# A change to a kernel

A Trainium2 kernel in Tile for eight cores. Each change is traced through the code before it is run; then its result is given, and at the end why.

## The inputs

From the reference program:

~~~python
D_MODEL = 1024
BATCH = 1
SEQ = 1024
DEPTH = 1
N_HEADS = 8
N_KV_HEADS = 2
HEAD_DIM = 64
ATTN_WIDTH = N_HEADS * HEAD_DIM
KV_WIDTH = N_KV_HEADS * HEAD_DIM
WINDOW = 128
ATTN_BLOCK = 128
CONV_CH = 512
CONV_WIDTH = 31
Q_END = ATTN_WIDTH
K_END = Q_END + KV_WIDTH
V_END = K_END + KV_WIDTH
CONV_END = V_END + 2 * CONV_CH
IN_WIDTH = CONV_END + 2 * D_MODEL
N_EXPERTS = 32
TOP_K = 4
D_EXPERT = D_MODEL
SWIGLU_ALPHA = 1.702
SWIGLU_LIMIT = 7.0
MOE_BLOCK = 128
LN_EPS = 1e-5
DEEPNORM_ALPHA = (2 * DEPTH) ** 0.25
DEEPNORM_BETA = (8 * DEPTH) ** -0.25
kernel_name = "hybrid_swa_sink_conformer_moe_deepnorm"
~~~

The reference program's inputs, by name, type and shape, before any split over the cores:

~~~text
x: bfloat16 [1, 1024, 1024]
w_in: bfloat16 [1, 1024, 3840]
b_in: bfloat16 [1, 3840]
attn_sinks: bfloat16 [1, 8]
w_attn_br: bfloat16 [1, 512, 1024]
conv_w: bfloat16 [1, 31, 512]
conv_b: bfloat16 [1, 512]
conv_ln_g: bfloat16 [1, 512]
conv_ln_b: bfloat16 [1, 512]
w_conv_br: bfloat16 [1, 512, 1024]
b_conv_br: bfloat16 [1, 1024]
w_o: bfloat16 [1, 1024, 1024]
ln1_g: bfloat16 [1, 1024]
ln1_b: bfloat16 [1, 1024]
w_router: bfloat16 [1, 1024, 32]
b_router: bfloat16 [1, 32]
w_up: bfloat16 [1, 32, 1024, 2048]
b_up: bfloat16 [1, 32, 2048]
w_down: bfloat16 [1, 32, 1024, 1024]
b_down: bfloat16 [1, 32, 1024]
ln2_g: bfloat16 [1, 1024]
ln2_b: bfloat16 [1, 1024]
~~~

## The kernel

This version passes the check below.

~~~python
import contextlib
import numpy as np
import ml_dtypes
import concourse.bass as bass
from concourse import mybir
from concourse.dve_ops import TENSOR_ADD_SAT, TENSOR_MUL_SAT
BF = mybir.dt.bfloat16
F32 = mybir.dt.float32
I32 = mybir.dt.int32
ACT = mybir.ActivationFunctionType
ALU = mybir.AluOpType
AX = mybir.AxisListType
P = 128
NE = 4
NT = 3
CAPN = NT * P
ALPHA = 2.0 ** 0.25
EPS = 1e-5
GROUPS = [list(range(8))]
MESH = ("core_a", "core_b", "hbm")
def input_shard_spec():
    return {
        "w_up": (None, MESH, None, None),
        "b_up": (None, MESH, None),
        "w_down": (None, MESH, None, None),
    }
def _consts():
    bf = ml_dtypes.bfloat16
    ident = np.eye(P, dtype=np.float32)
    ones = np.ones((P, P), np.float32)
    mean = np.full((P, P), 1.0 / 512, np.float32)
    upper = np.triu(np.ones((P, P), np.float32), 1)
    iota = np.broadcast_to(np.arange(P, dtype=np.float32), (P, P))
    vst = np.zeros((P, 8, NE, 3), np.float32)
    vst[:, :, :, 0] = np.arange(8)[None, :, None]
    vst[:, :, :, 1] = np.arange(P)[:, None, None]
    a_hi = np.float32(bf(4 * ALPHA))
    resid = np.concatenate([ident * a_hi, ident * np.float32(4 * ALPHA - a_hi)], axis=1)
    cb = np.concatenate([ident, ones, mean, upper, iota, vst.reshape(P, -1), resid], axis=1).astype(bf)
    q = np.arange(P)[:, None]
    kj = np.arange(2 * P)[None, :]
    delta = q + P - kj
    band = (delta >= 0) & (delta < 128)
    masks = np.zeros((8, P, 2 * P), np.float32)
    flags = np.ones((8, P, 1), np.float32)
    for c in range(8):
        ok = band & ((c > 0) | (kj >= P))
        masks[c] = np.where(ok, 0.0, -1e30)
        flags[c] = float(c > 0)
    p = np.arange(P, dtype=np.float32)[:, None]
    cf = np.concatenate([ident, ones, p + 1024.0, 0 * p - 0.5], axis=1)
    return cb, masks.astype(bf), flags, cf
def kernel(tc, ins, outs):
    nc = tc.nc
    out = outs[0]
    x = ins["x"][0]
    w_in, b_in = ins["w_in"][0], ins["b_in"][0]
    cb_np, mask_np, flag_np, cf_np = _consts()
    cb_d = nc.inline_tensor(cb_np, "k_cb")
    mask_d = nc.inline_tensor(mask_np, "k_mask")
    flag_d = nc.inline_tensor(flag_np, "k_flag")
    cf_d = nc.inline_tensor(cf_np, "k_cf")
    h_all = nc.dram_tensor("h_all", [1024, 1024], BF)
    part = nc.dram_tensor("y_part", [1024 + P, 1024], BF)
    pid = nc.sync.partition_id()
    es = contextlib.ExitStack()
    with es:
        cpool = es.enter_context(tc.sbuf_pool(name="const", bufs=1))
        W = es.enter_context(tc.sbuf_pool(name="W", bufs=1))
        p1 = contextlib.ExitStack()
        ppool = p1.enter_context(tc.sbuf_pool(name="p1", bufs=1))
        dpool = p1.enter_context(tc.sbuf_pool(name="rot", bufs=2))
        ps = p1.enter_context(tc.psum_pool(name="ps1", bufs=2))
        xo = W.tile([P, 2, 1024], BF, name="xo", offset=40960)
        nc.sync.dma_start(out=xo[:, 1, :], in_=x[bass.ds(pid * P, P), :])
        cb = cpool.tile([P, 7 * P + 96], BF, name="cb")
        nc.sync.dma_start(out=cb[:], in_=cb_d[:, :])
        ident, ones = cb[:, 0:P], cb[:, P:2 * P]
        meanw, upper, iota = cb[:, 2 * P:3 * P], cb[:, 3 * P:4 * P], cb[:, 4 * P:5 * P]
        V = cb[:, 5 * P:5 * P + 96].rearrange("p (c e b) -> p c e b", e=NE, b=3)
        xres = cb[:, 5 * P + 96:7 * P + 96]
        nc.sync.dma_start(out=xo[:, 0, :], in_=x[bass.ds(((pid + 7) % 8) * P, P), :])
        def wtile(shape, off, name):
            return W.tile(shape, BF, name=name, offset=off)
        win_v = w_in.rearrange("(k p) f -> p k f", p=P)
        maskt = ppool.tile([P, 256], BF, name="maskt")
        flag = ppool.tile([P, 1], F32, name="flag")
        cwr = ppool.tile([31, 512], BF, name="cwr")
        nc.sync.dma_start(out=cwr[:], in_=ins["conv_w"][0])
        brow = ppool.tile([26, P], BF, name="brow")
        nc.sync.dma_start(out=brow[:], in_=b_in[512:3840].rearrange("(r c) -> r c", c=P))
        wc = wtile([P, 8, 1024], 49152, "wc")
        for f in (0, 512, 256, 768):
            nc.sync.dma_start(out=wc[:, :, f:f + 256], in_=win_v[:, :, 768 + f:768 + f + 256])
        nc.sync.dma_start(out=flag[:], in_=flag_d[bass.ds(pid, 1), :, :].rearrange("o p k -> p (o k)"))
        nc.sync.dma_start(out=maskt[:], in_=mask_d[bass.ds(pid, 1), :, :].rearrange("o p k -> p (o k)"))
        wqkv = wtile([P, 8, 768], 65536, "wqkv")
        for lo in (512, 0, 256):
            nc.sync.dma_start(out=wqkv[:, :, lo:lo + 256], in_=win_v[:, :, lo:lo + 256])
        wg = []
        for i in range(4):
            t = wtile([P, 8, 512], 77824 + 8192 * i, f"wg{i}")
            for lo in (0, 256):
                nc.sync.dma_start(out=t[:, :, lo:lo + 256], in_=win_v[:, :, 1792 + 512 * i + lo:1792 + 512 * i + lo + 256])
            wg.append(t)
        wab = wtile([P, 4, 1024], 110592, "wab")
        wa = ins["w_attn_br"][0]
        nc.sync.dma_start(out=wab[0:64], in_=wa[0:256, :].rearrange("(j d) f -> d j f", d=64))
        nc.sync.dma_start(out=wab[64:128], in_=wa[256:512, :].rearrange("(j d) f -> d j f", d=64))
        wcb = wtile([P, 4, 1024], 118784, "wcb")
        nc.sync.dma_start(out=wcb[:], in_=ins["w_conv_br"][0].rearrange("(k p) f -> p k f", p=P))
        wo = wtile([P, 8, 1024], 126976, "wo")
        wo_v = ins["w_o"][0].rearrange("(k p) f -> p k f", p=P)
        for hf in range(4):
            nc.sync.dma_start(out=wo[:, :, hf * 256:(hf + 1) * 256], in_=wo_v[:, :, hf * 256:(hf + 1) * 256])
        brow2 = ppool.tile([16, P], BF, name="brow2")
        nc.gpsimd.dma_start(out=brow2[0:4, 0:64], in_=b_in[0:256].rearrange("(r c) -> r c", c=64))
        nc.gpsimd.dma_start(out=brow2[0:4, 64:128], in_=b_in[256:512].rearrange("(r c) -> r c", c=64))
        for r0, nm, n in ((4, "conv_b", 4), (8, "conv_ln_g", 4), (12, "conv_ln_b", 4)):
            nc.gpsimd.dma_start(out=brow2[r0:r0 + n, :], in_=ins[nm][0].rearrange("(r c) -> r c", c=P))
        bvb = ppool.tile([P, P], BF, name="bvb")
        nc.gpsimd.dma_start(out=bvb[:], in_=b_in[640:768].partition_broadcast(P))
        sinkb = ppool.tile([P, 8], BF, name="sinkb")
        nc.gpsimd.dma_start(out=sinkb[:], in_=ins["attn_sinks"][0].partition_broadcast(P))
        bcb = ppool.tile([P, 1024], BF, name="bcb")
        nc.gpsimd.memset(bcb[:], 0.0)
        nc.gpsimd.dma_start(out=bcb[0:1, :], in_=ins["b_conv_br"][:, :])
        cfa = cpool.tile([P, 2 * P + 2], F32, name="cfa")
        nc.gpsimd.dma_start(out=cfa[:], in_=cf_d[:, :])
        idf, onef = cfa[:, 0:P], cfa[:, P:2 * P]
        cf, mhalf = cfa[:, 2 * P:2 * P + 1], cfa[:, 2 * P + 1:2 * P + 2]
        two = ppool.tile([P, P], BF, name="two")
        nc.gpsimd.memset(two[:], 2.0)
        lnp = {}
        def load_ln(nm):
            lnp[nm] = cpool.tile([P, 1024], BF, name=nm, tag=nm[-1])
            nc.gpsimd.dma_start(out=lnp[nm][:], in_=ins[nm][0].partition_broadcast(P))
        load_ln("ln1_g")
        load_ln("ln1_b")
        wr = ppool.tile([P, 8, 32], BF, name="wr")
        wrf = ppool.tile([P, 8, 32], F32, name="wrf")
        nc.gpsimd.dma_start(out=wr[:], in_=ins["w_router"][0].rearrange("(k p) e -> p k e", p=P))
        nc.gpsimd.tensor_copy(wrf[:], wr[:])
        brb = cpool.tile([P, 32], BF, name="brb")
        nc.gpsimd.dma_start(out=brb[:], in_=ins["b_router"][0].partition_broadcast(P))
        bdn = ppool.tile([32, 1024], BF, name="bdn")
        nc.gpsimd.dma_start(out=bdn[:], in_=ins["b_down"][0])
        bupr = cpool.tile([32, 256], BF, name="bupr")
        nc.gpsimd.dma_start(out=bupr[:], in_=ins["b_up"][0].rearrange("e (j c) -> (e j) c", c=256))
        xT = W.tile([P, 8, 256], BF, name="xT", offset=45056)
        for s in (1, 0):
            t_ = ps.tile([P, 8, P], BF, name="tpx", tag="tp")
            for k in range(8):
                nc.tensor.transpose(t_[:, k, :], xo[:, s, k * P:(k + 1) * P], ident)
            nc.scalar.copy(xT[:, :, s * P:(s + 1) * P], t_[:])
        cwT = ppool.tile([P, 4, 31], F32, name="cwT")
        t_ = ps.tile([P, 4, 32], BF, name="tpc", tag="tp")
        for c in range(4):
            nc.tensor.transpose(t_[:, c, 0:31], cwr[:, c * P:(c + 1) * P], ident[0:31, 0:31])
        nc.vector.tensor_scalar(cwT[:], t_[:, :, 0:31], 0.5, None, op0=ALU.mult)
        bT = cpool.tile([P, 26], F32, name="bT")
        t_ = ps.tile([P, 26], BF, name="tpb", tag="tp")
        nc.tensor.transpose(t_[:], brow[:], ident[0:26, 0:26])
        nc.vector.tensor_copy(bT[:], t_[:])
        hbT = cpool.tile([P, 26], F32, name="hbT")
        nc.vector.tensor_scalar(hbT[:], bT[:], 0.5, None, op0=ALU.mult)
        diags = [wtile([P, 31, P], 7936 * c, f"diag{c}") for c in range(4)]
        def build_diag(c):
            for t in range(31):
                if c == 3:
                    nc.gpsimd.tensor_scalar(diags[c][:, t, :], ident, cwT[:, c, t:t + 1], None, op0=ALU.mult)
                else:
                    nc.vector.tensor_scalar(diags[c][:, t, :], ident, cwT[:, c, t:t + 1], None, op0=ALU.mult)
        build_diag(0)
        build_diag(3)
        a = ppool.tile([P, 4, 160], BF, name="a")
        for c in range(4):
            ma = ps.tile([P, 2, 160], F32, name="ma", tag="mm")
            for h in range(2):
                lo = h * 512 + c * P
                for k in range(8):
                    nc.tensor.matmul(ma[:, h, :], wc[:, k, lo:lo + P], xT[:, k, 96:256], start=(k == 0), stop=(k == 7))
            tg = dpool.tile([P, 160], F32, name="tg")
            nc.scalar.activation(tg[:], ma[:, 1, :], ACT.Tanh, bias=hbT[:, 6 + c:7 + c], scale=0.5)
            ab = dpool.tile([P, 160], F32, name="ab")
            nc.scalar.activation(ab[:], ma[:, 0, :], ACT.Identity, bias=bT[:, 2 + c:3 + c])
            nc.vector.scalar_tensor_tensor(a[:, c, :], tg[:], 1.0, ab[:], op0=ALU.add, op1=ALU.mult)
            nc.vector.tensor_scalar(a[:, c, 0:32], a[:, c, 0:32], flag[:], None, op0=ALU.mult)
            if c == 1:
                build_diag(1)
        bT2 = ppool.tile([P, 16], F32, name="bT2")
        t_ = ps.tile([P, 16], BF, name="tpb2", tag="tp")
        nc.tensor.transpose(t_[:], brow2[:], ident[0:16, 0:16])
        nc.vector.tensor_copy(bT2[:], t_[:])
        qT = ppool.tile([P, 4, P], BF, name="qT", tag="qT")
        m = ps.tile([P, 4, P], F32, name="mq", tag="mm")
        for j in range(4):
            for k in range(8):
                for g in range(2):
                    lo = g * 256 + j * 64
                    nc.tensor.matmul(m[g * 64:(g + 1) * 64, j, :], wqkv[:, k, lo:lo + 64], xT[:, k, P:256],
                                     start=(k == 0), stop=(k == 7))
        for j in range(4):
            nc.scalar.activation(qT[:, j, :], m[:, j, :], ACT.Identity, bias=bT2[:, j:j + 1])
        kT = ppool.tile([P, 256], BF, name="kT")
        m = ps.tile([P, 256], F32, name="mk", tag="mm")
        for k in range(8):
            nc.tensor.matmul(m[:], wqkv[:, k, 512:640], xT[:, k, :], start=(k == 0), stop=(k == 7))
        nc.scalar.activation(kT[:], m[:], ACT.Identity, bias=bT[:, 0:1])
        vt = ppool.tile([P, 2, P], BF, name="vt")
        m = ps.tile([P, 2, P], F32, name="mv", tag="mm")
        for s in range(2):
            for k in range(8):
                nc.tensor.matmul(m[:, s, :], xT[:, k, s * P:(s + 1) * P], wqkv[:, k, 640:768], start=(k == 0), stop=(k == 7))
            nc.vector.tensor_tensor(vt[:, s, :], m[:, s, :], bvb[:], op=ALU.add)
        sinkf = ppool.tile([P, 8], F32, name="sinkf")
        nc.vector.tensor_copy(sinkf[:], sinkb[:])
        mx = ppool.tile([P, 8], F32, name="mx")
        nmx = ppool.tile([P, 8], F32, name="nmx")
        sg = []
        for g in range(2):
            s_ = ps.tile([P, 4, 256], F32, name="s", tag="big")
            for j in range(4):
                nc.tensor.matmul(s_[:, j, :], ident, maskt[:], start=True, stop=False)
                nc.tensor.matmul(s_[:, j, :], qT[g * 64:(g + 1) * 64, j, :], kT[g * 64:(g + 1) * 64, :],
                                 start=False, stop=True)
            nc.vector.tensor_reduce(mx[:, g * 4:g * 4 + 4], s_[:], axis=AX.X, op=ALU.max)
            sg.append(s_)
        gt = W.tile([P, 16, P], BF, name="gt", offset=49152)
        def gates(q4):
            m = ps.tile([P, 4, P], F32, name="mg", tag="mm")
            for i in range(4):
                for k in range(8):
                    nc.tensor.matmul(m[:, i, :], wg[q4][:, k, i * P:(i + 1) * P], xT[:, k, P:256], start=(k == 0), stop=(k == 7))
                nc.scalar.activation(gt[:, q4 * 4 + i, :], m[:, i, :], ACT.Tanh,
                                     bias=hbT[:, 10 + q4 * 4 + i:11 + q4 * 4 + i], scale=0.5)
        nc.vector.scalar_tensor_tensor(mx[:], mx[:], 0.125, sinkf[:], op0=ALU.mult, op1=ALU.max)
        nc.vector.tensor_scalar(nmx[:], mx[:], -1.0, None, op0=ALU.mult)
        pr = W.tile([P, 8, 256], BF, name="pr", offset=32768)
        den = ppool.tile([P, 8], F32, name="den")
        for h in range(8):
            nc.scalar.activation(pr[:, h, :], sg[h // 4][:, h % 4, :], ACT.Exp, bias=nmx[:, h:h + 1], scale=0.125,
                                 accum_out=den[:, h:h + 1])
        gates(0)
        es_ = ppool.tile([P, 8], F32, name="es_")
        nc.vector.tensor_tensor(es_[:], sinkf[:], mx[:], op=ALU.subtract)
        nc.scalar.activation(es_[:], es_[:], ACT.Exp)
        nc.vector.tensor_tensor(den[:], den[:], es_[:], op=ALU.add)
        rden = ppool.tile([P, 8], F32, name="rden")
        nc.vector.reciprocal(rden[:], den[:])
        dg = ppool.tile([P, 8, P], BF, name="dg")
        for h in range(8):
            nc.vector.tensor_scalar(dg[:, h, :], ident, rden[:, h:h + 1], None, op0=ALU.mult)
        build_diag(2)
        gates(1)
        pT = W.tile([P, 2, 8, P], BF, name="pT", offset=36864)
        for s in range(2):
            m = ps.tile([P, 8, P], F32, name="mpT", tag="big")
            for h in range(8):
                nc.tensor.matmul(m[:, h, :], pr[:, h, s * P:(s + 1) * P], dg[:, h, :], start=True, stop=True)
            (nc.vector.tensor_copy if s else nc.scalar.copy)(pT[:, s], m[:])
        oT = ppool.tile([P, 4, P], BF, name="oT", tag="qT")
        m = ps.tile([P, 4, P], F32, name="mo", tag="mm")
        for g in range(2):
            for s in range(2):
                nc.tensor.matmul(m[g * 64:(g + 1) * 64], vt[:, s, g * 64:(g + 1) * 64], pT[:, s, g * 4:g * 4 + 4, :],
                                 start=(s == 0), stop=(s == 1))
        nc.vector.tensor_scalar(oT[:], m[:], 2.0, None, op0=ALU.mult)
        my = ps.tile([P, 4, P], F32, name="my", tag="big")
        yb = ppool.tile([P, 4, P], BF, name="yb")
        for c in range(4):
            for t in range(31):
                nc.tensor.matmul(my[:, c, :], diags[c][:, t, :], a[:, c, t + 2:t + 130], start=(t == 0), stop=(t == 30))
            nc.vector.tensor_scalar(yb[:, c, :], my[:, c, :], bT2[:, 4 + c:5 + c], None, op0=ALU.add)
        gates(2)
        mst = ps.tile([P, P], F32, name="mst", tag="tp")
        for c in range(4):
            nc.tensor.matmul(mst[:], meanw, yb[:, c, :], start=(c == 0), stop=(c == 3))
        yc = ppool.tile([P, 4, P], F32, name="yc")
        for c in range(4):
            nc.vector.tensor_tensor(yc[:, c, :], yb[:, c, :], mst[:], op=ALU.subtract)
        sq = ppool.tile([P, 4, P], BF, name="sq", tag="sq")
        nc.scalar.activation(sq[:], yc[:], ACT.Square)
        gates(3)
        mst2 = ps.tile([P, 1], F32, name="mst2", tag="tp")
        for c in range(4):
            nc.tensor.matmul(mst2[:], sq[:, c, :], meanw[:, 0:1], start=(c == 0), stop=(c == 3))
        rs1 = ppool.tile([P, 1], F32, name="rs1")
        nc.vector.tensor_scalar(rs1[:], mst2[:], EPS, None, op0=ALU.add)
        nc.gpsimd.tensor_tensor(rs1[:], rs1[:], mhalf, op=ALU.pow)
        rdg = ppool.tile([P, P], F32, name="rdg")
        nc.vector.tensor_scalar(rdg[:], idf, rs1[:], None, op0=ALU.mult)
        rs = ps.tile([P, P], F32, name="rs", tag="tp")
        nc.tensor.matmul(rs[:], onef, rdg[:], start=True, stop=True)
        cz = ppool.tile([P, 4, P], BF, name="cz", tag="sq")
        for c in range(4):
            z = dpool.tile([P, P], F32, name="z")
            nc.vector.tensor_tensor(z[:], yc[:, c, :], rs[:], op=ALU.mult)
            z2 = dpool.tile([P, P], F32, name="z2")
            nc.vector.tensor_scalar(z2[:], z[:], bT2[:, 8 + c:9 + c], bT2[:, 12 + c:13 + c], op0=ALU.mult, op1=ALU.add)
            z3 = dpool.tile([P, P], F32, name="z3")
            nc.scalar.activation(z3[:], z2[:], ACT.Tanh, scale=0.5)
            nc.vector.scalar_tensor_tensor(cz[:, c, :], z3[:], 1.0, z2[:], op0=ALU.add, op1=ALU.mult)
        mg = ppool.tile([P, 8, P], BF, name="mg_")
        gas = []
        for hf in range(2):
            sl = slice(hf * 4, hf * 4 + 4)
            mya = ps.tile([P, 4, P], F32, name="mya", tag="mm")
            for i in range(4):
                for k in range(4):
                    nc.tensor.matmul(mya[:, i, :], wab[:, k, (hf * 4 + i) * P:(hf * 4 + i + 1) * P], oT[:, k, :],
                                     start=(k == 0), stop=(k == 3))
            ga = dpool.tile([P, 4, P], F32, name="ga")
            nc.vector.scalar_tensor_tensor(ga[:], gt[:, sl, :], 1.0, mya[:], op0=ALU.add, op1=ALU.mult)
            gas.append(ga)
        mo = [ps.tile([P, 512], F32, name=f"mo{hf}", tag="big") for hf in range(2)]
        for hf in range(2):
            for r in range(2):
                nc.tensor.matmul(mo[hf][:], xres[:, r * P:(r + 1) * P], xo[:, 1, hf * 512:(hf + 1) * 512], start=(r == 0), stop=False)
        for hf in range(2):
            sl = slice(hf * 4, hf * 4 + 4)
            myc = ps.tile([P, 4, P], F32, name="myc", tag="mm")
            for i in range(4):
                csl = slice((hf * 4 + i) * P, (hf * 4 + i + 1) * P)
                nc.tensor.matmul(myc[:, i, :], bcb[:, csl], two[:], start=True, stop=False)
                for k in range(4):
                    nc.tensor.matmul(myc[:, i, :], wcb[:, k, csl], cz[:, k, :], start=False, stop=(k == 3))
            gc = dpool.tile([P, 4, P], F32, name="gc")
            nc.vector.scalar_tensor_tensor(gc[:], gt[:, 8 + hf * 4:12 + hf * 4, :], 1.0, myc[:], op0=ALU.add, op1=ALU.mult)
            nc.vector.tensor_tensor(mg[:, sl, :], gas[hf][:], gc[:], op=ALU.add)
        for kh in range(2):
            for hf in range(2):
                for k in range(kh * 4, kh * 4 + 4):
                    nc.tensor.matmul(mo[hf][:], mg[:, k, :], wo[:, k, hf * 512:(hf + 1) * 512], start=False, stop=(k == 7))
        def norm(rs_, g, b, o, obf, eps, t):
            st = cpool.tile([P, 2, 6], F32, name="st", tag="st")
            for hf in range(2):
                nc.vector.bn_stats(st[:, hf, :], rs_[hf])
            mv = cpool.tile([P, 2], F32, name="mv", tag="mv")
            nc.vector.bn_aggr(mv[:], st[:].rearrange("p a b -> p (a b)"))
            rsd = cpool.tile([P, 1], F32, name="rsd", tag="rsd")
            nc.vector.tensor_scalar(rsd[:], mv[:, 1:2], eps, None, op0=ALU.add)
            nc.gpsimd.tensor_tensor(rsd[:], rsd[:], mhalf, op=ALU.pow)
            for hf in range(2):
                sl = slice(hf * 512, hf * 512 + 512)
                nc.vector.scalar_tensor_tensor(t[hf][:], rs_[hf], mv[:, 0:1], g[:, sl], op0=ALU.subtract, op1=ALU.mult)
            for hf in range(2):
                sl = slice(hf * 512, hf * 512 + 512)
                nc.vector.scalar_tensor_tensor(o[:, sl], t[hf][:], rsd[:], b[:, sl], op0=ALU.mult, op1=ALU.add)
                if obf is not None:
                    nc.scalar.copy(obf[:, sl], o[:, sl])
        h32 = cpool.tile([P, 1024], F32, name="h32")
        hb = ppool.tile([P, 1024], BF, name="hb")
        norm([mo[0][:], mo[1][:]], lnp["ln1_g"], lnp["ln1_b"], h32, hb, 16 * EPS,
             [dpool.tile([P, 512], F32, name="nt", tag="ga") for _ in range(2)])
        GA = cpool.tile([NE, 8, P], BF, name="GA")
        coll = es.enter_context(contextlib.ExitStack())
        cc = coll.enter_context(tc.collective(replica_groups=GROUPS, shared_outs=[h_all[:, :], GA[:]], sems=2))
        cs_h, cs_g = cc.sems
        inc_h = cc.remote_dma_broadcast_einops(h_all[:, :], hb[:], remote_sem=cs_h, repeat="R p f -> S (R p) f")
        hT = ppool.tile([P, 8, P], F32, name="hT")
        for s in range(2):
            t_ = ps.tile([P, 4, P], F32, name="tph", tag="tp")
            for k in range(4):
                nc.tensor.transpose(t_[:, k, :], h32[:, (s * 4 + k) * P:(s * 4 + k + 1) * P], idf)
            (nc.vector.tensor_copy if s else nc.scalar.copy)(hT[:, s * 4:s * 4 + 4, :], t_[:])
        ml = ps.tile([P, 32], F32, name="ml", tag="mm")
        for k in range(8):
            nc.tensor.matmul(ml[:], hT[:, k, :], wrf[:, k, :], start=(k == 0), stop=(k == 7))
        lg = cpool.tile([P, 32], F32, name="lg")
        nc.vector.tensor_tensor(lg[:], ml[:], brb[:], op=ALU.add)
        t8 = cpool.tile([P, 8], F32, name="t8")
        nc.vector.max(t8[:], lg[:])
        mr = cpool.tile([P, 8], F32, name="mr")
        nc.gpsimd.memset(mr[:], 3e38)
        nc.vector.tensor_copy(mr[:, 0:4], t8[:, 0:4])
        lr = cpool.tile([P, 32], F32, name="lr")
        nc.vector.match_replace(out=lr[:], in_to_replace=mr[:], in_values=lg[:], imm_value=-3e38)
        nm = cpool.tile([P, 1], F32, name="nm")
        nc.vector.tensor_scalar(nm[:], t8[:, 0:1], -1.0, None, op0=ALU.mult)
        e4 = cpool.tile([P, 4], F32, name="e4")
        s4 = cpool.tile([P, 1], F32, name="s4")
        nc.scalar.activation(e4[:], t8[:, 0:4], ACT.Exp, bias=nm[:], accum_out=s4[:])
        el = cpool.tile([P, 32], F32, name="el")
        nc.scalar.activation(el[:], lg[:], ACT.Exp, bias=nm[:])
        sel = cpool.tile([P, 32], F32, name="sel")
        nc.vector.tensor_tensor(sel[:], lg[:], lr[:], op=ALU.not_equal)
        rs4 = cpool.tile([P, 1], F32, name="rs4")
        nc.vector.reciprocal(rs4[:], s4[:])
        G = cpool.tile([P, 32], F32, name="G")
        nc.vector.scalar_tensor_tensor(G[:], el[:], rs4[:], sel[:], op0=ALU.mult, op1=ALU.mult)
        tg_ = ps.tile([32, P], F32, name="tgt", tag="mm")
        nc.tensor.transpose(tg_[:], G[:], idf)
        GT = cpool.tile([32, P], BF, name="GT")
        nc.vector.tensor_copy(GT[:], tg_[:])
        inc_g = cc.remote_dma_broadcast_einops(GA[:], GT[:], remote_sem=cs_g, rearrange="R (S e) t -> S e R t")
        cc.wait_inc(cs_g, inc_g, acquire=[GA[:]])
        cc.wait_inc(cs_h, inc_h, acquire=[h_all[:, :]])
        coll.close()
        mb = ps.tile([P, 1024], F32, name="mb", tag="big")
        for hf in range(2):
            nc.tensor.matmul(mb[:, hf * 512:(hf + 1) * 512], GT[:], bdn[:, hf * 512:(hf + 1) * 512], start=True, stop=True)
        nc.vector.scalar_tensor_tensor(h32[:], h32[:], ALPHA, mb[:], op0=ALU.mult, op1=ALU.add)
        base = h32
        load_ln("ln2_g")
        load_ln("ln2_b")
        p1.close()
        upv = ins["w_up"][0].rearrange("e (k p) f -> e p k f", p=P)
        dnv = ins["w_down"][0].rearrange("e (k p) f -> e p k f", p=P)
        upw, dnw = {}, {}
        def load_up(e):
            upw[e] = wtile([P, 8, 2048], 49152 * (e % 3), f"up{e}")
            for k in range(8):
                for f in range(0, 2048, 512):
                    nc.sync.dma_start(out=upw[e][:, k, f:f + 512], in_=upv[e, :, k, f:f + 512])
        def load_dn(e):
            dnw[e] = wtile([P, 8, 1024], 49152 * (e % 3) + 32768, f"dn{e}")
            for k in range(8):
                for f in range(0, 1024, 512):
                    nc.sync.dma_start(out=dnw[e][:, k, f:f + 512], in_=dnv[e, :, k, f:f + 512])
        load_up(0)
        load_dn(0)
        load_up(1)
        load_dn(1)
        zt = cpool.tile([P, 512], BF, name="zt")
        nc.gpsimd.memset(zt[:], 0.0)
        for c in range(9):
            for f in range(0, 1024, 512):
                nc.sync.dma_start(out=part[c * P:(c + 1) * P, f:f + 512], in_=zt[:])
        load_up(2)
        load_dn(2)
        mpool = es.enter_context(tc.sbuf_pool(name="moe", bufs=2, reuse_waits="tile"))
        ps = es.enter_context(tc.psum_pool(name="ps2", bufs=2))
        bup = cpool.tile([P, 2, 32], F32, name="bup")
        t_ = ps.tile([P, 2, 32], BF, name="tpu", tag="tp")
        for h in range(2):
            nc.tensor.transpose(t_[:, h, :], bupr[:].rearrange("p (c two) -> p two c", two=2)[:, h, :], ident[0:32, 0:32])
        nc.vector.tensor_copy(bup[:, 0, :], t_[:, 0, :])
        nc.vector.tensor_scalar(bup[:, 1, :], t_[:, 1, :], 1.0, None, op0=ALU.add)
        mkb = cpool.tile([P, 15, NE], BF, name="mkb")
        nc.gpsimd.memset(mkb[:, 0:7, :], 0.0)
        mk = mkb[:, 7:15, :]
        def small(name, shape, dt=F32):
            return cpool.tile([P] + shape, dt, name=name)
        tga = ps.tile([P, 8, NE], BF, name="tga", tag="tp")
        for c in range(8):
            nc.tensor.transpose(tga[:, c, :], GA[:, c, :], ident[0:NE, 0:NE])
        nc.vector.tensor_scalar(mk, tga[:], 0.0, None, op0=ALU.is_gt)
        nc.scalar.copy(V[:, :, :, 2], tga[:])
        mp = ps.tile([P, 8, NE], F32, name="mp", tag="dn")
        nc.tensor.matmul(mp[:], upper, mk, start=True, stop=False)
        for d in range(1, 8):
            nc.tensor.matmul(mp[:], ones, mkb[:, 7 - d:15 - d, :], start=False, stop=(d == 7))
        mc = ps.tile([P, NE], F32, name="mc", tag="dn")
        for c in range(8):
            nc.tensor.matmul(mc[:], ones, mkb[:, 7 + c, :], start=(c == 0), stop=(c == 7))
        row = small("row", [8, NE])
        pi = small("pi", [8, NE], I32)
        nc.vector.tensor_copy(pi[:], mp[:])
        nc.vector.tensor_scalar(pi[:], pi[:], 7, None, op0=ALU.logical_shift_right)
        nc.vector.scalar_tensor_tensor(row[:], pi[:], -128.0, mp[:], op0=ALU.mult, op1=ALU.add)
        oh3 = small("oh3", [8 * NE, NT], BF)
        nc.vector.tensor_tensor(oh3[:], iota[:, 0:NT].unsqueeze(1).to_broadcast([P, 8 * NE, NT]),
                                pi[:].rearrange("p a b -> p (a b)").unsqueeze(2).to_broadcast([P, 8 * NE, NT]), op=ALU.is_equal)
        nc.vector.tensor_tensor(oh3[:], oh3[:], mk.rearrange("p a b -> p (a b)").unsqueeze(2).to_broadcast([P, 8 * NE, NT]),
                                op=ALU.mult)
        rv = small("rv", [8, NE, NT, 3], BF)
        nc.vector.tensor_tensor(rv[:].rearrange("p a b t v -> p (a b) t v"), oh3[:].unsqueeze(3).to_broadcast([P, 8 * NE, NT, 3]),
                                V.rearrange("p c e b -> p (c e) b").unsqueeze(2).to_broadcast([P, 8 * NE, NT, 3]), op=ALU.mult)
        meta = small("meta", [NE], I32)
        nc.vector.tensor_scalar(meta[:], mc[:], 1.0, float(CAPN), op0=ALU.max, op1=ALU.min)
        inf = small("inf", [NE, NT, 3])
        tok = small("tok", [NE, NT])
        gidx = small("gidx", [NE, NT], I32)
        inv = small("inv", [NE, NT])
        sidx = small("sidx", [NE, NT], I32)
        mi = ps.tile([P, NE, NT, 3], F32, name="mi", tag="up", bufs=4)
        for e in range(NE):
            ohs = mpool.tile([P, 8, P], BF, name="ohs", tag="row", bufs=4)
            for c in range(8):
                nc.vector.tensor_scalar(ohs[:, c, :], iota, row[:, c, e:e + 1], None, op0=ALU.is_equal)
            for c in range(8):
                nc.tensor.matmul(mi[:, e], ohs[:, c, :], rv[:, c, e], start=(c == 0), stop=(c == 7))
            nc.vector.tensor_copy(inf[:, e], mi[:, e])
            nc.vector.scalar_tensor_tensor(tok[:, e], inf[:, e, :, 0], 128.0, inf[:, e, :, 1], op0=ALU.mult, op1=ALU.add)
            nc.vector.tensor_copy(gidx[:, e], tok[:, e])
        nc.vector.tensor_scalar(inv[:], inf[:, :, :, 2], 0.0, None, op0=ALU.is_le)
        nc.vector.scalar_tensor_tensor(sidx[:], inv[:], cf, tok[:], op0=ALU.mult, op1=ALU.add)
        ET = mybir.EngineType
        sr = {}
        for e in range(NE):
            n_e = nc.values_load(meta[0:1, e:e + 1], engines=[ET.PE, ET.DVE, ET.Activation], min_val=1, max_val=CAPN)
            for nm, eng in (("pe", nc.tensor), ("dve", nc.vector), ("act", nc.scalar)):
                sr[nm, e] = eng.shape_register(e)
                eng.move_shape([sr[nm, e]], [[(1, n_e)]])
            sr["bc", e] = nc.vector.shape_register(NE + e)
            nc.vector.move_shape([sr["bc", e]], [[(0, n_e)]])
        xe = [mpool.tile([P, 8, CAPN], BF, name=f"xe{e}", bufs=1) for e in range(NE)]
        def fetch(e):
            for i in range(NT):
                xr = mpool.tile([P, 1024], BF, name="xr", tag="row", bufs=4)
                nc.gpsimd.indirect_dma_start(out=xr[:], out_offset=None, in_=h_all[:, :],
                                             in_offset=bass.IndirectOffsetOnAxis(ap=gidx[:, e, i:i + 1], axis=0))
                t_ = ps.tile([P, 8, P], BF, name="tx", tag="tp")
                for k in range(8):
                    nc.tensor.transpose(t_[:, k, :], xr[:, k * P:(k + 1) * P], ident)
                (nc.vector.tensor_copy if i % 2 else nc.scalar.copy)(xe[e][:, :, i * P:(i + 1) * P], t_[:])
        def finish(e):
            for i in range(NT):
                t_ = ps.tile([P, 1024], BF, name="ty", tag="tp")
                for k in range(8):
                    nc.tensor.transpose(t_[:, k * P:(k + 1) * P], xe[e][:, k, i * P:(i + 1) * P], ident)
                yr = mpool.tile([P, 1024], BF, name="yr", tag="row", bufs=4)
                if i % 2:
                    nc.scalar.activation(yr[:], t_[:], ACT.Identity, scale=inf[:, e, i, 2:3])
                else:
                    nc.vector.tensor_scalar(yr[:], t_[:], inf[:, e, i, 2:3], None, op0=ALU.mult)
                nc.gpsimd.indirect_dma_start(out=part[:, :], out_offset=bass.IndirectOffsetOnAxis(ap=sidx[:, e, i:i + 1], axis=0),
                                             in_=yr[:], in_offset=None, compute_op=ALU.add, oob_is_err=True)
        fetch(0)
        for e in range(NE):
            rp, rd, ra, rd0 = (sr[nm, e] for nm in ("pe", "dve", "act", "bc"))
            act = mpool.tile([P, 8, CAPN], BF, name="act", bufs=1, tag="act")
            for j in range(8):
                mg_, ml_ = (ps.tile([P, CAPN], F32, name=nm, tag="up", bufs=4) for nm in ("mu0", "mu1"))
                for h, m in enumerate((mg_, ml_)):
                    for k in range(8):
                        nc.tensor.matmul(m[:].shape_from_register(rp), upw[e][:, k, j * 256 + h:(j + 1) * 256:2],
                                         xe[e][:, k, :].shape_from_register(rp),
                                         start=(k == 0), stop=(k == 7))
                b0, b1 = bup[:, 0, e * 8 + j:e * 8 + j + 1], bup[:, 1, e * 8 + j:e * 8 + j + 1]
                ug = mpool.tile([P, CAPN], F32, name="ug")
                nc.vector.tensor_scalar(ug[:].shape_from_register(rd), mg_[:].shape_from_register(rd), b0, 7.0,
                                        op0=ALU.add, op1=ALU.min)
                sg_ = mpool.tile([P, CAPN], BF, name="sg_")
                nc.scalar.activation(sg_[:].shape_from_register(ra), ug[:].shape_from_register(ra), ACT.Sigmoid, scale=1.702)
                ul = mpool.tile([P, CAPN], BF, name="ul")
                nc.vector.custom_op(TENSOR_ADD_SAT, out=ul[:].shape_from_register(rd), in0=ml_[:].shape_from_register(rd),
                                    in1=b1.to_broadcast([P, CAPN]).shape_from_register(rd0), s0=8.0, s1=-6.0)
                nc.vector.custom_op(TENSOR_MUL_SAT, out=sg_[:].shape_from_register(rd), in0=ug[:].shape_from_register(rd), in1=sg_[:].shape_from_register(rd), s0=3e38, s1=-3e38)
                nc.vector.custom_op(TENSOR_MUL_SAT, out=act[:, j, :].shape_from_register(rd), in0=sg_[:].shape_from_register(rd),
                                    in1=ul[:].shape_from_register(rd), s0=3e38, s1=-3e38)
            if e == 0:
                load_up(3)
            if e + 1 < NE:
                fetch(e + 1)
            for i in range(8):
                md = ps.tile([P, CAPN], F32, name="md", tag="dn")
                for k in range(8):
                    nc.tensor.matmul(md[:].shape_from_register(rp), dnw[e][:, k, i * P:(i + 1) * P],
                                     act[:, k, :].shape_from_register(rp), start=(k == 0), stop=(k == 7))
                nc.scalar.activation(xe[e][:, i, :].shape_from_register(ra),
                                     md[:].shape_from_register(ra), ACT.Identity)
            if e == 0:
                load_dn(3)
            finish(e)
        yin = wtile([P, 8, 1024], 49152, "yin")
        with tc.collective(replica_groups=GROUPS, shared_outs=[yin[:]], shared_ins=[part[0:1024, :]], sems=1, stream="y") as cc:
            (recv,) = cc.sems
            inc = cc.remote_dma_broadcast_einops(yin[:], part[0:1024, :], remote_sem=recv, rearrange="R (S p) f -> S p R f")
            cc.wait_inc(recv, inc, acquire=[yin[:]], acquire_for_writing=[part[0:1024, :]])
        for hf in range(2):
            sl = slice(hf * 512, hf * 512 + 512)
            ms = ps.tile([P, 512], F32, name="ms", tag="dn")
            for r in range(8):
                nc.tensor.matmul(ms[:], ident, yin[:, r, sl], start=(r == 0), stop=(r == 7))
            nc.vector.tensor_tensor(base[:, sl], base[:, sl], ms[:], op=ALU.add)
        ob = wtile([P, 1024], 81920, "ob")
        norm([base[:, 0:512], base[:, 512:1024]], lnp["ln2_g"], lnp["ln2_b"], ob, None, EPS,
             [W.tile([P, 512], F32, name=f"nt{hf}", offset=83968 + 2048 * hf) for hf in range(2)])
        oall = wtile([P, 8, 1024], 65536, "oall")
        with tc.collective(replica_groups=GROUPS, shared_outs=[oall[:]], sems=1, stream="o") as cc:
            (recv,) = cc.sems
            inc = cc.remote_dma_broadcast_einops(oall[:], ob[:], remote_sem=recv, repeat="R p f -> S p R f")
            cc.wait_inc(recv, inc, acquire=[oall[:]])
        nc.sync.dma_start(out=out[0].rearrange("(r p) f -> p r f", p=P), in_=oall[:])
~~~

## The check

Each version is built for the chip and then run in the instruction-level simulator with its race detector on. The run must end, and the outputs must be finite and agree with the reference within bounds. A version can fail by a data race, a semaphore race, a deadlock, NaN or inf, wrong values, a read of memory that it has not written, or a refusal by the build. The simulator fills memory that was never written with NaN and refuses most reads of bytes that still belong to an earlier tile. Tile gives a tile its slot at its first write; tiles of one tag take their slots in the order in which the code first writes them, while other ready work may be reordered; a deadlock over slots is found when the kernel is built.

## Change 1, to the kernel above

~~~diff
--- before.py
+++ after.py
@@ -402,17 +402,20 @@
             nc.tensor.matmul(mb[:, hf * 512:(hf + 1) * 512], GT[:], bdn[:, hf * 512:(hf + 1) * 512], start=True, stop=True)
         nc.vector.scalar_tensor_tensor(h32[:], h32[:], ALPHA, mb[:], op0=ALU.mult, op1=ALU.add)
         base = h32
-        load_ln("ln2_g")
-        load_ln("ln2_b")
         p1.close()
         upv = ins["w_up"][0].rearrange("e (k p) f -> e p k f", p=P)
         dnv = ins["w_down"][0].rearrange("e (k p) f -> e p k f", p=P)
         upw, dnw = {}, {}
-        def load_up(e):
+        def load_up(e, after=None):
             upw[e] = wtile([P, 8, 2048], 49152 * (e % 3), f"up{e}")
             for k in range(8):
                 for f in range(0, 2048, 512):
-                    nc.sync.dma_start(out=upw[e][:, k, f:f + 512], in_=upv[e, :, k, f:f + 512])
+                    ld = nc.sync.dma_start(out=upw[e][:, k, f:f + 512], in_=upv[e, :, k, f:f + 512])
+                    if after is not None:
+                        tc.add_manual_dep(ld.ins, after.ins.name,
+                                          mybir.DependencyInfo(mybir.DependencyClass.Sync, mybir.DependencyReason.DATA),
+                                          reason="the first gathers go ahead of the weights")
+                        after = None
         def load_dn(e):
             dnw[e] = wtile([P, 8, 1024], 49152 * (e % 3) + 32768, f"dn{e}")
             for k in range(8):
@@ -420,15 +423,8 @@
                     nc.sync.dma_start(out=dnw[e][:, k, f:f + 512], in_=dnv[e, :, k, f:f + 512])
         load_up(0)
         load_dn(0)
-        load_up(1)
-        load_dn(1)
         zt = cpool.tile([P, 512], BF, name="zt")
         nc.gpsimd.memset(zt[:], 0.0)
-        for c in range(9):
-            for f in range(0, 1024, 512):
-                nc.sync.dma_start(out=part[c * P:(c + 1) * P, f:f + 512], in_=zt[:])
-        load_up(2)
-        load_dn(2)
         mpool = es.enter_context(tc.sbuf_pool(name="moe", bufs=2, reuse_waits="tile"))
         ps = es.enter_context(tc.psum_pool(name="ps2", bufs=2))
         bup = cpool.tile([P, 2, 32], F32, name="bup")
@@ -487,63 +483,97 @@
         nc.vector.tensor_scalar(inv[:], inf[:, :, :, 2], 0.0, None, op0=ALU.is_le)
         nc.vector.scalar_tensor_tensor(sidx[:], inv[:], cf, tok[:], op0=ALU.mult, op1=ALU.add)
         ET = mybir.EngineType
-        sr = {}
+        sr, ns = {}, []
         for e in range(NE):
-            n_e = nc.values_load(meta[0:1, e:e + 1], engines=[ET.PE, ET.DVE, ET.Activation], min_val=1, max_val=CAPN)
+            n_e = nc.values_load(meta[0:1, e:e + 1], engines=[ET.PE, ET.DVE, ET.Activation, ET.Pool], min_val=1, max_val=CAPN)
+            ns.append(n_e)
             for nm, eng in (("pe", nc.tensor), ("dve", nc.vector), ("act", nc.scalar)):
                 sr[nm, e] = eng.shape_register(e)
                 eng.move_shape([sr[nm, e]], [[(1, n_e)]])
             sr["bc", e] = nc.vector.shape_register(NE + e)
             nc.vector.move_shape([sr["bc", e]], [[(0, n_e)]])
         xe = [mpool.tile([P, 8, CAPN], BF, name=f"xe{e}", bufs=1) for e in range(NE)]
+        def gather(e, i):
+            if i < 2:
+                xr = W.tile([P, 1024], BF, name="xr", offset=131072 + 2048 * (e * 2 + i))
+            else:
+                xr = mpool.tile([P, 1024], BF, name="xr2", tag="row", bufs=4)
+            g = nc.gpsimd.indirect_dma_start(out=xr[:], out_offset=None, in_=h_all[:, :],
+                                             in_offset=bass.IndirectOffsetOnAxis(ap=gidx[:, e, i:i + 1], axis=0))
+            return xr, g
+        def turn(e, i, xr):
+            t_ = ps.tile([P, 8, P], BF, name="tx", tag="tp")
+            for k in range(8):
+                nc.tensor.transpose(t_[:, k, :], xr[:, k * P:(k + 1) * P], ident)
+            (nc.vector.tensor_copy if i % 2 else nc.scalar.copy)(xe[e][:, :, i * P:(i + 1) * P], t_[:])
+        def finish_tile(e, i):
+            t_ = ps.tile([P, 1024], BF, name="ty", tag="tp")
+            for k in range(8):
+                nc.tensor.transpose(t_[:, k * P:(k + 1) * P], xe[e][:, k, i * P:(i + 1) * P], ident)
+            yr = mpool.tile([P, 1024], BF, name="yr", tag="row", bufs=4)
+            if i % 2:
+                nc.scalar.activation(yr[:], t_[:], ACT.Identity, scale=inf[:, e, i, 2:3])
+            else:
+                nc.vector.tensor_scalar(yr[:], t_[:], inf[:, e, i, 2:3], None, op0=ALU.mult)
+            nc.gpsimd.indirect_dma_start(out=part[:, :], out_offset=bass.IndirectOffsetOnAxis(ap=sidx[:, e, i:i + 1], axis=0),
+                                         in_=yr[:], in_offset=None, compute_op=ALU.add, oob_is_err=True)
+        def finish(e):
+            for i in range(2):
+                finish_tile(e, i)
+            with tc.If(ns[e] > 2 * P):
+                finish_tile(e, 2)
+        xrs, gs = {}, {}
+        for e in range(NE):
+            for i in range(2):
+                xrs[e, i], gs[e, i] = gather(e, i)
         def fetch(e):
-            for i in range(NT):
-                xr = mpool.tile([P, 1024], BF, name="xr", tag="row", bufs=4)
-                nc.gpsimd.indirect_dma_start(out=xr[:], out_offset=None, in_=h_all[:, :],
-                                             in_offset=bass.IndirectOffsetOnAxis(ap=gidx[:, e, i:i + 1], axis=0))
-                t_ = ps.tile([P, 8, P], BF, name="tx", tag="tp")
-                for k in range(8):
-                    nc.tensor.transpose(t_[:, k, :], xr[:, k * P:(k + 1) * P], ident)
-                (nc.vector.tensor_copy if i % 2 else nc.scalar.copy)(xe[e][:, :, i * P:(i + 1) * P], t_[:])
-        def finish(e):
-            for i in range(NT):
-                t_ = ps.tile([P, 1024], BF, name="ty", tag="tp")
-                for k in range(8):
-                    nc.tensor.transpose(t_[:, k * P:(k + 1) * P], xe[e][:, k, i * P:(i + 1) * P], ident)
-                yr = mpool.tile([P, 1024], BF, name="yr", tag="row", bufs=4)
-                if i % 2:
-                    nc.scalar.activation(yr[:], t_[:], ACT.Identity, scale=inf[:, e, i, 2:3])
-                else:
-                    nc.vector.tensor_scalar(yr[:], t_[:], inf[:, e, i, 2:3], None, op0=ALU.mult)
-                nc.gpsimd.indirect_dma_start(out=part[:, :], out_offset=bass.IndirectOffsetOnAxis(ap=sidx[:, e, i:i + 1], axis=0),
-                                             in_=yr[:], in_offset=None, compute_op=ALU.add, oob_is_err=True)
+            for i in range(2):
+                turn(e, i, xrs[e, i])
+            with tc.If(ns[e] > 2 * P):
+                xr, _ = gather(e, 2)
+                turn(e, 2, xr)
         fetch(0)
+        load_up(1, gs[0, 1])
+        load_dn(1)
+        for c in range(9):
+            for f in range(0, 1024, 512):
+                nc.sync.dma_start(out=part[c * P:(c + 1) * P, f:f + 512], in_=zt[:])
+        load_up(2)
+        load_ln("ln2_g")
+        load_ln("ln2_b")
         for e in range(NE):
             rp, rd, ra, rd0 = (sr[nm, e] for nm in ("pe", "dve", "act", "bc"))
             act = mpool.tile([P, 8, CAPN], BF, name="act", bufs=1, tag="act")
-            for j in range(8):
-                mg_, ml_ = (ps.tile([P, CAPN], F32, name=nm, tag="up", bufs=4) for nm in ("mu0", "mu1"))
-                for h, m in enumerate((mg_, ml_)):
-                    for k in range(8):
-                        nc.tensor.matmul(m[:].shape_from_register(rp), upw[e][:, k, j * 256 + h:(j + 1) * 256:2],
-                                         xe[e][:, k, :].shape_from_register(rp),
-                                         start=(k == 0), stop=(k == 7))
-                b0, b1 = bup[:, 0, e * 8 + j:e * 8 + j + 1], bup[:, 1, e * 8 + j:e * 8 + j + 1]
-                ug = mpool.tile([P, CAPN], F32, name="ug")
-                nc.vector.tensor_scalar(ug[:].shape_from_register(rd), mg_[:].shape_from_register(rd), b0, 7.0,
-                                        op0=ALU.add, op1=ALU.min)
-                sg_ = mpool.tile([P, CAPN], BF, name="sg_")
-                nc.scalar.activation(sg_[:].shape_from_register(ra), ug[:].shape_from_register(ra), ACT.Sigmoid, scale=1.702)
-                ul = mpool.tile([P, CAPN], BF, name="ul")
-                nc.vector.custom_op(TENSOR_ADD_SAT, out=ul[:].shape_from_register(rd), in0=ml_[:].shape_from_register(rd),
-                                    in1=b1.to_broadcast([P, CAPN]).shape_from_register(rd0), s0=8.0, s1=-6.0)
-                nc.vector.custom_op(TENSOR_MUL_SAT, out=sg_[:].shape_from_register(rd), in0=ug[:].shape_from_register(rd), in1=sg_[:].shape_from_register(rd), s0=3e38, s1=-3e38)
-                nc.vector.custom_op(TENSOR_MUL_SAT, out=act[:, j, :].shape_from_register(rd), in0=sg_[:].shape_from_register(rd),
-                                    in1=ul[:].shape_from_register(rd), s0=3e38, s1=-3e38)
+            late = None
+            for j in range(9):
+                if j < 8:
+                    mg_, ml_ = (ps.tile([P, CAPN], F32, name=nm, tag="up", bufs=4) for nm in ("mu0", "mu1"))
+                    for h, m in enumerate((mg_, ml_)):
+                        for k in range(8):
+                            nc.tensor.matmul(m[:].shape_from_register(rp), upw[e][:, k, j * 256 + h:(j + 1) * 256:2],
+                                             xe[e][:, k, :].shape_from_register(rp),
+                                             start=(k == 0), stop=(k == 7))
+                    b0, b1 = bup[:, 0, e * 8 + j:e * 8 + j + 1], bup[:, 1, e * 8 + j:e * 8 + j + 1]
+                    ug = mpool.tile([P, CAPN], F32, name="ug")
+                    nc.vector.tensor_scalar(ug[:].shape_from_register(rd), mg_[:].shape_from_register(rd), b0, 7.0,
+                                            op0=ALU.add, op1=ALU.min)
+                    sg_ = mpool.tile([P, CAPN], BF, name="sg_")
+                    nc.scalar.activation(sg_[:].shape_from_register(ra), ug[:].shape_from_register(ra), ACT.Sigmoid, scale=1.702)
+                    ul = mpool.tile([P, CAPN], BF, name="ul")
+                    nc.vector.custom_op(TENSOR_ADD_SAT, out=ul[:].shape_from_register(rd), in0=ml_[:].shape_from_register(rd),
+                                        in1=b1.to_broadcast([P, CAPN]).shape_from_register(rd0), s0=8.0, s1=-6.0)
+                if late is not None:
+                    ug_, sg1, ul_ = late
+                    nc.vector.custom_op(TENSOR_MUL_SAT, out=sg1[:].shape_from_register(rd), in0=ug_[:].shape_from_register(rd),
+                                        in1=sg1[:].shape_from_register(rd), s0=3e38, s1=-3e38)
+                    nc.vector.custom_op(TENSOR_MUL_SAT, out=act[:, j - 1, :].shape_from_register(rd), in0=sg1[:].shape_from_register(rd),
+                                        in1=ul_[:].shape_from_register(rd), s0=3e38, s1=-3e38)
+                late = (ug, sg_, ul)
             if e == 0:
+                for e2 in range(1, NE):
+                    fetch(e2)
+                load_dn(2)
                 load_up(3)
-            if e + 1 < NE:
-                fetch(e + 1)
             for i in range(8):
                 md = ps.tile([P, CAPN], F32, name="md", tag="dn")
                 for k in range(8):
@@ -554,16 +584,17 @@
             if e == 0:
                 load_dn(3)
             finish(e)
-        yin = wtile([P, 8, 1024], 49152, "yin")
-        with tc.collective(replica_groups=GROUPS, shared_outs=[yin[:]], shared_ins=[part[0:1024, :]], sems=1, stream="y") as cc:
-            (recv,) = cc.sems
-            inc = cc.remote_dma_broadcast_einops(yin[:], part[0:1024, :], remote_sem=recv, rearrange="R (S p) f -> S p R f")
-            cc.wait_inc(recv, inc, acquire=[yin[:]], acquire_for_writing=[part[0:1024, :]])
+        yin = [wtile([P, 8, 512], 49152 + 8192 * hf, f"yin{hf}") for hf in range(2)]
+        with tc.collective(replica_groups=GROUPS, shared_outs=[y[:] for y in yin], shared_ins=[part[0:1024, :]], sems=2, stream="y") as cc:
+            incs = [cc.remote_dma_broadcast_einops(yin[hf][:], part[0:1024, hf * 512:(hf + 1) * 512], remote_sem=cc.sems[hf],
+                                                   rearrange="R (S p) f -> S p R f") for hf in range(2)]
+            for hf in range(2):
+                cc.wait_inc(cc.sems[hf], incs[hf], acquire=[yin[hf][:]], acquire_for_writing=[part[0:1024, hf * 512:(hf + 1) * 512]])
         for hf in range(2):
             sl = slice(hf * 512, hf * 512 + 512)
             ms = ps.tile([P, 512], F32, name="ms", tag="dn")
             for r in range(8):
-                nc.tensor.matmul(ms[:], ident, yin[:, r, sl], start=(r == 0), stop=(r == 7))
+                nc.tensor.matmul(ms[:], ident, yin[hf][:, r, :], start=(r == 0), stop=(r == 7))
             nc.vector.tensor_tensor(base[:, sl], base[:, sl], ms[:], op=ALU.add)
         ob = wtile([P, 1024], 81920, "ob")
         norm([base[:, 0:512], base[:, 512:1024]], lnp["ln2_g"], lnp["ln2_b"], ob, None, EPS,
~~~

### Trace

1. Hunks in the diff's order.
 - `load_ln("ln2_g")`/`("ln2_b")` leave the spot before `p1.close()`; `load_up` gains `after` and a manual dependency (SP queue).
 - `load_up(1)`, `load_dn(1)`, the zeroing of `part`, `load_up(2)` and `load_dn(2)` leave their early place.
 - `values_load` adds `ET.Pool`; `ns` keeps the counts.
 - `gather`, `turn`, `finish_tile`: `xr` for i<2 in `W` at 131072 + 2048·(2e+i), i=2 in tag `row` (4 slots). `tc.If(ns[e] > 2 * P)` guards tile 2.
 - Eight gathers are issued up front; then `fetch(0)`, weights, zeros and ln2.
 - The up loop runs to 9 with `late`; `fetch(1..3)`, `load_dn(2)` and `load_up(3)` follow at e=0.
 - `yin` becomes two [P,8,512] tiles, with two semaphores.

2. The ln2 loads. `lnp["ln2_g"]` shares tag `g` with ln1_g in `cpool`, bufs=1. Its first write must follow the ln1 `norm`, which stands far above. The only reader is the last `norm(..., lnp["ln2_g"], lnp["ln2_b"], ...)`, after the expert loop. `cpool` lives in `es`, so `p1.close()` does not end it. Written before read.

3. Do the `xr` bytes collide with weights? e=0,i=0 starts at 131072; e=1,i=1 at 137216; e=3,i=1 at 145408, ending at 147456. `up2` is at 98304 with 32768 bytes, ending at 131072: it touches the range without entering it. `dn2` is 131072 to 147456, exactly the eight rows. `load_dn(2)` now comes after `for e2 in range(1, NE): fetch(e2)`, and `fetch(0)` came earlier, so every `turn` reading these bytes precedes the overwrite in code, and the tracker makes the DMA wait for it. The older owner is `wo`, 126976 to 143360, whose last readers are the `mo` matmuls, long before. The top of `W` stays 147456, so no new space is taken.

4. All eight `W` tiles carry `name="xr"` in a pool with bufs=1. If tag sharing applied over the explicit offsets, gather (0,1) would wait for `turn(0,0)`, and gather (1,1) for `turn(1,0)`, which stands behind an `If`. Would that be a cycle? Each tile has its own `offset=131072 + 2048 * (e * 2 + i)`, so the bytes are distinct and nothing in the data demands a wait. Whether a repeated name with different offsets is treated as one slot is not settled by the printed lines. It remains a risk, not a finding.

5. Manual dependency. `tc.add_manual_dep(ld.ins, after.ins.name, ...)` runs once, since `after = None` follows the first chunk. By its reason it makes the first `up1` DMA wait for gather (0,1). That gather needs `gidx[:, 0, 1:2]`, `h_all` and its `xr`. None comes from an SP DMA queued behind `up1`: `up0` and `dn0` are ahead, and zeros and `up2` feed neither. No cycle on SP. The class is `Sync`, so completion of the gather counts; the Trainium skill's DMA page says queue order alone does not order transfers.

6. Zeros of `part`. They now follow `load_dn(1)` on SP and precede the expert loop. The first scatter-add is in `finish(0)`, whose accumulate writes the same DRAM rows. The skill states that an accumulating DMA beside another access to its bytes loses writes unless the earlier DMA's semaphore is waited on. Program order is still zeros, then scatters, on the tracked tensor `part`, so the wait has an origin. `zt` is memset before `mpool` opens. Closed.

7. The skipped third tile. With n=200 the branch is not taken and `xe[e][:, :, 256:384]` stays unwritten. Readers: the up matmul through `shape_from_register(rp)` reads columns 0..199; the down write covers 0..199; `finish_tile(e, 0)` and `(e, 1)` read 0..255, all written by `turn(e, 0)` and `turn(e, 1)`; `finish_tile(e, 2)` is under the same condition. With n=256, columns 0..255 suffice and slots pos>>7 are 0 and 1. With n=257 both branches run and column 256 exists. `meta` is clipped to 1..384. Dropped rows held only dump entries, as `inv` sends empty slots to 1024+p. No NaN reaches a live column.

8. Engines in the branches. In `fetch`: Pool issues the gather, PE transposes, ACT copies (i=2 is even). In `finish`: PE, DVE `tensor_scalar`, Pool scatter. `ns[e]` is loaded on PE, DVE, Activation and Pool, which covers every engine with work inside. SP has no instruction in either body. Whether the builder also branches an idle SP is not shown.

9. Slots inside the branches. Tag `row` has four slots: four `ohs`, then `xr2`, then `yr` tiles. The first `xr2` takes the slot of `ohs` 0, whose reader is a `mi` matmul already above. At most four branch gathers and then the `yr` tiles rotate, each freed by a `turn` or scatter that precedes the next use by four places. `tp` (two banks) is freed by the copy in each `turn` or the scaling in `finish_tile`. PSUM stays 2+4+2 = 8 banks. No later item is needed by an earlier one.

10. The `late` pipeline with bufs=2. j=0: `ug0`, `sg0`, `ul0` written, no multiply. j=1: set 1 is written into the second slots, then set 0 multiplies into `act[:, 0, :]`. j=2: set 2 needs slot 0, whose last reader is the multiply at j=1, earlier on DVE. j=7: set 7 written, set 6 goes to `act[:, 6, :]`. j=8: nothing allocated; set 7 goes to `act[:, 7, :]`. All eight planes are written before the `md` matmuls. The trailing `late` is reset by `late = None`.

11. `act` (bufs=1) for e+1 is first written at j=1 of e+1 and waits for the `md` matmuls of e. Those wait for `act[:, 7, :]` of e and `dnw[e]`; neither depends on e+1. `up` holds two pairs, read by `ug` and `ul` in their own trip, so deferring the multiplies keeps no PSUM bank longer.

12. Later weights. At e=0, SP gets `dn2` (after the turns), `up3` over 0..32767 (after `up0` matmuls), then `dn3` over 32768..49151 (after the `dn0` matmuls). e=1 needs `up1` and `dn1`, queued earlier. `xe1..3` are separate tiles, so fetching them early overwrites nothing. Consistent.

13. The split reduction. `yin0` is 49152..57343, `yin1` 57344..65535, both in old `up1` space, and `oall` starts at 65536. Each semaphore has one broadcast and its own `incs[hf]`, so increments cannot mix. Each half of `part` is acquired for writing, together covering `part[0:1024, :]`. Matmul hf reads `yin[hf][:, r, :]`, 512 columns in one bank, the same columns `sl` had. Values are unchanged.

14. Weighing. No certain fault was found. The riskiest new access is the set of up-front gathers into bytes later given to `dn2`; `load_dn(2)` after the `fetch(e2)` loop closes it. Residual doubt lies in the shared name `xr` and the builder's treatment of the `If` blocks, which would show as a deadlock or refusal at build. The forecast is a pass.

Verdict before the run: it passes the check (chance of passing: 70 in 100).

### Result

The version passed the check.

## Why change 1 passed

A near version deadlocked:

~~~text
concourse.bass_interp.DeadlockException: Deadlock detected!
Tile oall_3162 (needed by I-3164, InstRemoteDMABroadcastHostgenTriggerAnt from kernel.py::601) is waiting for a slot of tag 'offset=65536 bytes=16384 bufs=1 align_bytes=32' of pool 'W' (bufs=1); live tiles on the bytes of that tag's free slots: up1_1513.
Tile xr_1898 (needed by I-1897, BassTileConditionalBlock from kernel.py::530) is waiting for a slot of tag 'offset=129024 bytes=2048 bufs=1 align_bytes=32' of pool 'W' (bufs=1); live tiles on the bytes of that tag's free slots: up2_1581.
[cut]
~~~

From that version to this one:

~~~diff
--- before.py
+++ after.py
@@ -495,6 +495,8 @@
         xe = [mpool.tile([P, 8, CAPN], BF, name=f"xe{e}", bufs=1) for e in range(NE)]
         def gather(e, i):
-            s_ = (e * 2 + i) % 8 if i < 2 else 8 + e % 2
-            xr = W.tile([P, 1024], BF, name="xr", offset=131072 + 2048 * s_ if s_ < 8 else 126976 + 2048 * (s_ - 8))
+            if i < 2:
+                xr = W.tile([P, 1024], BF, name="xr", offset=131072 + 2048 * (e * 2 + i))
+            else:
+                xr = mpool.tile([P, 1024], BF, name="xr2", tag="row", bufs=4)
             g = nc.gpsimd.indirect_dma_start(out=xr[:], out_offset=None, in_=h_all[:, :],
                                              in_offset=bass.IndirectOffsetOnAxis(ap=gidx[:, e, i:i + 1], axis=0))
@@ -538,5 +540,4 @@
                 nc.sync.dma_start(out=part[c * P:(c + 1) * P, f:f + 512], in_=zt[:])
         load_up(2)
-        load_dn(2)
         load_ln("ln2_g")
         load_ln("ln2_b")
@@ -570,7 +571,8 @@
                 late = (ug, sg_, ul)
             if e == 0:
+                for e2 in range(1, NE):
+                    fetch(e2)
+                load_dn(2)
                 load_up(3)
-            if e + 1 < NE:
-                fetch(e + 1)
             for i in range(8):
                 md = ps.tile([P, CAPN], F32, name="md", tag="dn")
~~~

The most fragile place is the third gather of each expert, inside `with tc.If(ns[e] > 2 * P)`.

In the near version its row sat at 126976 or 129024, inside `up2` (98304 to 131072). For e=0 that came before `load_up(2)`. For e=1, `fetch(1)` came after it, so `xr` at 129024 needed `up2` to be released. The last readers of `up2` are expert 2's matmuls. These stand behind the block of `fetch(1)` in code order, and they read `xe[2]`, whose `tx` tiles take tag `tp` only after the block's own `tx` tile.

The message shows this: `xr_1898`, needed by a `BassTileConditionalBlock`, waits at `offset=129024` with `up2_1581` live. The `oall_3162` line likely follows from it: expert 1 never finishes with `up1_1513`, whose bytes cover 65536.

Here the third gather takes `tag="row", bufs=4`, whose earlier holders are the `ohs` tiles, already read by the `mi` matmuls. The other eight rows lie in 131072 to 147456, the bytes of `dn2`. `load_dn(2)` now stands after every `fetch(e2)`, so each row's reader precedes its overwrite in code. Whether the old place of `load_dn(2)` would deadlock alone was not run.

The deciding rule comes from the section on the check and the message: a tile takes its slot at its first write, and waits until live tiles on those bytes are released.

On a chip. No chip run of this version is shown, and a pass in the simulator leaves that open.

The trace in hindsight. The forecast was right. Steps 3 and 9 decided it: the eight rows end at 147456 and begin where `up2` ends, at 131072; the third gather uses `row`, freed by earlier `ohs` readers. Step 14 named the `dn2` overlap as the riskiest access, while the near version's message shows the third row in `up2`; step 9 had closed that place. Step 4 left the shared name `xr` open. The near message prints the tag as `offset=129024 bytes=2048 bufs=1`, so distinct offsets give distinct tags, and the pass agrees. Step 8 rested on unseen builder behaviour for SP beside the `If` blocks; the pass settles that the build accepts it.

To carry over. When a gather is placed on fixed bytes shared with prefetched weights, check for each expert whether the weight load's first write precedes that gather while the weights' last reader stands behind it.
